# A change to a kernel

A Trainium2 kernel in raw Bass. Each change is traced through the code before it is run; then its result is given, and at the end why.

## The inputs

From the reference program:

~~~python
D_MODEL = 1024
BATCH = 1
SEQ = 256
DEPTH = 1
DEC_BATCH = 8
DEC_SEQ = 1
PAST_LEN = 1024
PAGE_SIZE = 128
HEAD_DIM = 64
NSA_HEADS = 8
NSA_GROUPS = 2
NSA_HPG = NSA_HEADS // NSA_GROUPS
CMP_BLK = 32
CMP_STRIDE = 16
SEL_BLK = 64
N_SEL = 16
WINDOW = 512
MOBA_HEADS = 8
MOBA_BLK = 256
MOBA_TOPK = 3
N_BUCKETS = 32
MAX_DISTANCE = 1024
PEER_HEADS = 8
PEER_N_KEYS = 128
PEER_HALF = 128
PEER_TOPK = 16
N_EXPERTS = PEER_N_KEYS * PEER_N_KEYS
NSA_QB = 64
MOBA_QB = 16
PEER_BLK = 256
DN_ALPHA = (2 * DEPTH) ** 0.25
DN_BETA = (8 * DEPTH) ** -0.25
LN_EPS = 1e-5
NEG = -1e30
SPLIT_SIZES = (NSA_HEADS * HEAD_DIM, 4 * NSA_GROUPS * HEAD_DIM, 2 * NSA_GROUPS * HEAD_DIM,
               3 * NSA_HEADS, MOBA_HEADS * HEAD_DIM, 2 * MOBA_HEADS * HEAD_DIM, 2 * D_MODEL)
N_IN = sum(SPLIT_SIZES)
kernel_name = 'hybrid_nsa_moba_peer_step'
_drawn_inputs = setup_inputs
def setup_inputs(seed: int = 0) -> dict:
    key = jax.random.key(seed)
    ks = jax.random.split(key, 24)
    f32 = jnp.float32
    n_pages = PAST_LEN // PAGE_SIZE
    n_pool = (DEC_BATCH * n_pages * 5) // 4
    win_len = min(WINDOW, PAST_LEN)
    def nrm(k, shape, scale):
        return jax.random.normal(k, shape, f32) * scale
    page_table = jax.random.permutation(ks[5], n_pool)[:DEC_BATCH * n_pages].reshape(DEC_BATCH, n_pages).astype(jnp.int32)
    return {
        'x_prompt': nrm(ks[0], (BATCH, SEQ, D_MODEL), 1.0),
        'x_sample': nrm(ks[1], (DEC_BATCH, DEC_SEQ, D_MODEL), 1.0),
        'cache_nsa': nrm(ks[2], (DEPTH, n_pool, PAGE_SIZE, 4, NSA_GROUPS, HEAD_DIM), 1.0),
        'cache_moba': nrm(ks[3], (DEPTH, n_pool, PAGE_SIZE, 2, MOBA_HEADS, HEAD_DIM), 1.0),
        'state_nsa_win': nrm(ks[4], (DEPTH, DEC_BATCH, win_len, 2, NSA_GROUPS, HEAD_DIM), 1.0),
        'page_table': page_table,
        'w_in': nrm(ks[6], (DEPTH, D_MODEL, N_IN), D_MODEL ** -0.5),
        'nsa_cmp_pe': nrm(ks[7], (DEPTH, 2, CMP_BLK, HEAD_DIM), 0.02),
        'nsa_cmp_w': nrm(ks[8], (DEPTH, 2, CMP_BLK, HEAD_DIM, HEAD_DIM), (CMP_BLK * HEAD_DIM) ** -0.5),
        'w_branch_a': nrm(ks[9], (DEPTH, NSA_HEADS * HEAD_DIM, D_MODEL), (NSA_HEADS * HEAD_DIM) ** -0.5),
        'w_branch_b': nrm(ks[10], (DEPTH, MOBA_HEADS * HEAD_DIM, D_MODEL), (MOBA_HEADS * HEAD_DIM) ** -0.5),
        'w_out': nrm(ks[11], (DEPTH, D_MODEL, D_MODEL), DN_BETA * D_MODEL ** -0.5),
        'ln1_g': 1.0 + nrm(ks[12], (DEPTH, D_MODEL), 0.02),
        'ln1_b': nrm(ks[13], (DEPTH, D_MODEL), 0.02),
        'peer_wq': nrm(ks[14], (DEPTH, D_MODEL, PEER_HEADS * 2 * PEER_HALF), D_MODEL ** -0.5),
        'peer_keys': nrm(ks[15], (DEPTH, PEER_HEADS, 2, PEER_N_KEYS, PEER_HALF), PEER_HALF ** -0.5),
        'peer_u': nrm(ks[16], (DEPTH, N_EXPERTS, D_MODEL), D_MODEL ** -0.5),
        'peer_v': nrm(ks[17], (DEPTH, N_EXPERTS, D_MODEL), DN_BETA),
        'ln2_g': 1.0 + nrm(ks[18], (DEPTH, D_MODEL), 0.02),
        'ln2_b': nrm(ks[19], (DEPTH, D_MODEL), 0.02),
        'rel_bias': nrm(ks[20], (N_BUCKETS, NSA_HEADS + MOBA_HEADS), 0.5),
    }
def setup_inputs(seed=0):
    import zlib
    import numpy as np
    out = dict(_drawn_inputs(seed))
    spreads = {}
    factors = {'nsa_cmp_pe': 3.829, 'ln2_g': 2.91, 'ln2_b': 2.842}
    for name, (base, spread) in spreads.items():
        noise = np.random.default_rng([zlib.crc32(name.encode()), seed]).standard_normal(out[name].shape)
        drawn = base * np.exp(spread * noise) if base else spread * noise
        out[name] = jnp.asarray(drawn.astype(out[name].dtype))
    for name, factor in factors.items():
        out[name] = (out[name] * factor).astype(out[name].dtype)
    return out
~~~

## The kernel

This version passes the check below. Parts that the changes do not touch are left out, as marked.

~~~python
import math
from contextlib import ExitStack
import concourse.bass as bass
from concourse import mybir
F32 = mybir.dt.float32
U32 = mybir.dt.uint32
I32 = mybir.dt.int32
ALU = mybir.AluOpType
ACT = mybir.ActivationFunctionType
AXX = mybir.AxisListType.X
P = 128
D = 1024
KD = D // P
TP = 256
NB = 8
T = TP + NB
HD = 64
NPAIR = 4
# ... lines 19 to 21 left out
NCMP_P = TP // 16 - 1
NCMP_D = PAST // 16 - 1
NEG = -1e30
SCALE = HD ** -0.5
ALPHA = 2.0 ** 0.25
EPS = 1e-5
ROWS = NB * 8
TOPK = 16
NH = 8
T_QA, T_QB, T_KC, T_VC, T_KS, T_VS, T_KW, T_VW, T_KB, T_VB, T_GATE, T_MRG = 0, 4, 8, 9, 10, 11, 12, 13, 14, 18, 22, 23
# ... lines 32 to 43 left out
STRIP = 32
STRIPS = P // STRIP
UNROLL = 2
GROUPS = 8
HEAD_T = 2
SLOTS = 8
TURN_G = SLOTS // UNROLL
TURNS = P // 4 + 1
SAMPLE_TURN = P // 8 + 2 * HEAD_T
# ... lines 53 to 62 left out
C_ID = 0
# ... lines 64 to 82 left out
    slots, before, loads, last, count = [], [], [], {}, {}
# ... lines 84 to 94 left out
        last[slot] = n
# ... lines 96 to 105 left out
class Chain:
    def __init__(self, eng, sem):
        self.eng, self.sem, self.base, self.off = eng, sem, 0, 0
# ... lines 109 to 112 left out
    def loose(self, ins):
        self.off += 1
        ins.then_inc(self.sem, 1)
    def settle(self):
        self.eng.wait_ge(self.sem, self.base + self.off)
    def enter(self, i, per, first=0):
        self.start, self.per = self.base + self.off, per
        self.base, self.off = i * per + (self.start - first * per), 0
# ... lines 121 to 123 left out
def hybrid_layer(nc, a):
    ctx = ExitStack()
    with ctx:
        def sb(name, shape, dt=F32):
            return ctx.enter_context(nc.sbuf_tensor(name, shape, dt))
        def sem(name):
            return ctx.enter_context(nc.semaphore(name))
# ... lines 131 to 136 left out
        big = sb("big", [P, 16384])
        pg_r = sb("pg_r", [P, NPG * PGW])
        ps = ctx.enter_context(nc.psum_tensor("ps", [P, 8, 512], F32))
        kc_p = sb("kc_p", [P, 2, 17])
        vc_pn = sb("vc_pn", [NCMP_P, P])
        gate_n = sb("gate_n", [P, 2, 24])
        ptab = sb("ptab", [1, NB * NPG], I32)
        small = sb("small", [P, 128])
        ident = cst[:, C_ID:C_ID + P]
        feat = feat_r[:, :].rearrange("p (n t) -> p n t", t=T)
        xT = xT_r[:, :].rearrange("p (k t) -> p k t", t=T)
        ct = big[:, :].rearrange("p (a c g i n) -> p a c g i n", c=2, g=2, n=8, i=8)
        bias_p = pg_r[:, 0:4096].rearrange("p (h k) -> p h k", h=16)
        pages = ring[:, PGRING:RING, :].rearrange("p a b -> p (a b)").rearrange("p (g c) -> p g c", g=NPG)
        pages2 = pg_r[:, :].rearrange("p (g c) -> p g c", g=NPG)
        vpages = (pages, pages2)
# ... lines 153 to 159 stand in the diff
        win_v = big[:, 8192:12288].rearrange("p (b c d) -> p b c d", b=NB, c=4)
        win_k = big[:, 12288:16384].rearrange("p (b k) -> p b k", b=NB)
        w_out = [big[:, at:at + 4 * D].rearrange("p (n k) -> p n k", n=4) for at in (8192, 12288)]
        pm = big[:, 0:1025]
        psl = big[0:ROWS, 1025:2050]
        half0 = pg_r[:, 4096:5120].rearrange("p (n k) -> p n k", k=512)
        pw = big[0:ROWS, 2050:2563]
        pc = big[0:ROWS, 2563:2626]
        pTm = big[:, 2626:3138].rearrange("p (g r) -> p g r", r=ROWS)
        pTs = big[:, 3138:3650].rearrange("p (g r) -> p g r", r=ROWS)
        pTw = big[:, 3650:3906].rearrange("p (g r) -> p g r", r=ROWS)
        pTc = big[0:NCMP_D, 3906:3970]
        sel_m = big[:, 3970:4994].rearrange("p (r c) -> p r c", r=2)
        sel_n = big[:, 4994:5250].rearrange("p (r c) -> p r c", r=2)
# ... lines 174 to 180 left out
        o_part = big[:, 7426:7682]
        new_m, own_m, own_n = big[0:NB, 5376:5888], big[0:NB, 5888:6400], big[0:4 * NB, 6400:6528]
        imp, seg, blk = big[0:ROWS, 7682:7745], big[0:ROWS, 7745:7801], big[0:ROWS, 7801:7849]
# ... lines 184 to 188 left out
        vc_dT = big[:, 4608:4608 + NB * NCMP_D]
# ... lines 190 to 192 left out
        qbd_m = xT_r[:, 0:NB * P].rearrange("p (b j r) -> p b j r", b=NB, j=NPAIR)
# ... lines 194 to 233 left out
        uv_rows = big[:, :].rearrange("p (s c) -> p s c", s=SLOTS)
        h_scr = nc.dram_tensor("h_scr", (NB, D), F32).ap()
        g_scr = nc.dram_tensor("g_scr", (NB, P), F32).ap()
        e_scr = nc.dram_tensor("e_scr", (NB, P), U32).ap()
        s_scr = nc.dram_tensor("s_scr", (NB, NH * 256), F32).ap()
        cst_in, pt_in, xT_in, x_in = (sem(n) for n in ("cst_in", "pt_in", "xT_in", "x_in"))
        pe_in = sem("pe_in")
        w_in = [sem(f"w_in{i}") for i in range(RING)]
        w_used = sem("w_used")
        bias_in, biasd_in = sem("bias_in"), sem("biasd_in")
        proj_sb, gates_sb = sem("proj_sb"), sem("gates_sb")
# ... lines 245 to 253 stand in the diff
        kv_used = [sem("kv_used0"), sem("kv_used1")]
        vp_in = [[sem(f"vp_in{s}{q}") for q in range(4)] for s in range(2)]
        vp_used = [sem(f"vp_used{q}") for q in range(4)]
        strips_zero = sem("strips_zero")
        qbd_sb, ez_sb, sd_mm = (sem(n) for n in ("qbd_sb", "ez_sb", "sd_mm"))
        dmax_sb, dexp_sb, imp_rd, imp_mm, pd_sb, pdt_mm, pdt_sb, pnew_mm, pnz_sb = (
            sem(n) for n in ("dmax_sb", "dexp_sb", "imp_rd", "imp_mm", "pd_sb", "pdt_mm", "pdt_sb", "pnew_mm", "pnz_sb"))
        od_mm, od_sb, oc_mm, or_sb, od_T, oTd_sb = (
            sem(n) for n in ("od_mm", "od_sb", "oc_mm", "or_sb", "od_T", "oTd_sb"))
        m_sb, mix_sb, ln_in, h_sb, hT_mm, hT_sb = (
# ... lines 264 to 276 left out
        MRG_EARLY = 2
# ... lines 278 to 286 left out
        dve_own, pool_own, act_own = sem("dve_own"), sem("pool_own"), sem("act_own")
# ... lines 288 to 290 left out
        def load_segment(eng, g, landed):
            page = eng.value_load(ptab[0:1, bass.ds(g, 1)], min_val=0, max_val=79)
            eng.dma_start(big[:, :].rearrange("p (g k) -> p g k", k=2 * PAGE)[:, bass.ds(g, 1), :],
                          a["pack_cmp"][bass.ds(page, 1), :, :].rearrange("a p k -> p a k")).then_inc(landed, 16)
        def load_values(eng, places, b):
# ... lines 296 to 300 left out
            for q in places:
                if b >= 2:
                    eng.wait_ge(vp_used[q], b - 1)
                for g in range(2):
                    page = eng.value_load(ptab[0:1, b * NPG + 2 * q + g:b * NPG + 2 * q + g + 1], min_val=0, max_val=79)
                    eng.dma_start(vpages[b % 2][:, 2 * q + g:2 * q + g + 1, :],
                                  a["pack_kv"][1, bass.ds(page, 1), :, :].rearrange("a p c -> p a c")).then_inc(vp_in[b % 2][q], 16)
        @block.sync
        def _(sp):
# ... lines 310 to 318 left out
            with sp.Fori(1, turns) as it:
                for j in range(RING):
                    sp.wait_ge(w_used, it * RING + (j + 1 - RING))
                    sp.dma_start(ring[:, j:j + 1, :], a["wall"][bass.ds(it * RING + j, 1), :, :].rearrange("a p c -> p a c")
# ... lines 323 to 327 left out
            def load_chunk(which, b, first_page, buf, uses):
                if uses is not None:
                    sp.wait_ge(kv_used[buf], uses)
                for g in range(4):
                    page = sp.value_load(ptab[0:1, bass.ds(b * NPG + (first_page + g), 1)], min_val=0, max_val=79)
                    sp.dma_start(pages[:, buf * 4 + g:buf * 4 + g + 1, :],
                                 a["pack_kv"][which, bass.ds(page, 1), :, :].rearrange("a p c -> p a c")).then_inc(kv_in[buf], 16)
            for half in range(2):
# ... lines 336 to 341 left out
                with sp.Fori(1 - half, NB // 2) as i:
                    for r in range(2):
                        load_chunk(0, i * 2 + r, 4 * half, r, i + NB // 2 * half)
            sp.wait_ge(s_sb_, 4 * NPAIR - 1)
# ... lines 346 to 393 left out
            for n, (out, rows) in enumerate(((a["y_prompt"][0:P, :], x_n[:, 0, :]), (a["y_sample"], x_n[0:NB, 2, :]), (a["y_prompt"][P:TP, :], x_n[:, 1, :]))):
                for c in range(2):
                    sp.wait_ge(y_sb, 2 * n + c + 1)
                    sp.dma_start(out[:, c * 512:(c + 1) * 512], rows[:, c * 512:(c + 1) * 512]).then_inc(out_y, 16)
            sp.wait_ge(out_y, 96)
            sp.wait_ge(out_w, 16)
            sp.wait_ge(out_kv, 16 * 9)
        @block.gpsimd
        def _(pool):
            own = Chain(pool, pool_own)
            pool.dma_start(ptab[:, :], a["page_table"]).then_inc(pt_in, 16)
            pool.dma_start(kcx[:, :, :, TP // 2:], a["peT"]).then_inc(pe_in, 16)
            pool.wait_ge(pt_in, 16)
            with pool.Fori(0, NB * NPG - 2 * (T_MRG // 2)) as g:
# ... lines 408 to 431 stand in the diff
            qm = xT_r[:, 0:NB * P]
            for r in range(2):
                rows = slice(r * HD, (r + 1) * HD)
                for j in range(NPAIR):
                    st = j * STRIP + r
                    own(pool.tensor_scalar(qm[rows, st:st + (P + 2) * 7 + 1:P + 2], feat[rows, T_QB + j, TP:T], SCALE, None, ALU.mult))
                    st = j + 4 * r
# ... lines 439 to 446 stand in the diff
                zero = isinstance(turn, int) and turn == 0
                pool.tensor_copy(idx_r[:, half, :], idx_ap).then_inc(idx_st, 1)
                pool.wait_ge(idx_st, turn + 1)
                pool.sem_inc(idx_go, 1)
                for g in range(TURN_G):
                    if not zero:
                        pool.wait_ge(v_used, turn * SLOTS + (UNROLL * (g + 1) - SLOTS))
                        pool.sem_inc(idx_go, 1)
                    for s in range(UNROLL):
                        slot = g * UNROLL + s
                        if zero and slot in (4, 6):
                            pool.wait_ge(w_used, W_OUT + 4 * (slot // 2 - 1))
                        off = bass.IndirectOffsetOnAxis(ap=idx_r[:, half, slot:slot + 1], axis=0)
                        pool.indirect_dma_start(uv_rows[:, slot, :], None, a["peer_uv"], off).then_inc(uv_in[slot], 16)
            def rows_of_head(tt, h):
                pool.wait_ge(e_sb, found(tt, h))
                pool.sem_inc(idx_go, 1)
                for i in range(HEAD_T):
                    fetch_turn(h * HEAD_T + (turn0(tt, h) + i), i, eidx[:, tt, bass.ds(h * TOPK + i * SLOTS, SLOTS)])
            for tt in range(2):
# ... lines 467 to 471 left out
                with pool.Fori(1 + tt, NH) as h:
                    rows_of_head(tt, h)
        @block.scalar
        def _(act):
            act.sem_inc(proj_sb, 2)
            act.wait_ge(pt_in, 16)
            with act.Fori(0, T_MRG // 2) as i:
                for j in range(2):
                    load_segment(act, i * 2 + (NB * NPG - 2 * (T_MRG // 2) + j), cta_in)
                    act.wait_ge(w_used, i * 2 + (j + 1))
                    nc.scalar.copy(feat[:, bass.ds(i * 2 + j, 1), :], ps[:, j:j + 1, 0:T]).then_inc(proj_sb, 1)
            act.wait_ge(w_used, T_MRG)
            nc.scalar.copy(feat[:, T_GATE, :], ps[:, 0, 0:T]).then_inc(proj_sb, 1)
            act.wait_ge(proj_sb, T_MRG + 2)
            for c in range(2):
                for g in range(2):
                    for r in range(2):
                        nc.scalar.copy(kcx[r * HD:(r + 1) * HD, c, g, 0:TP // 2],
                                       feat[g * HD:(g + 1) * HD, T_KC + c, r:TP:2]).then_inc(kcx_sb, 1)
            for g in range(1, 12, 2):
                if g == 3:
                    nc.scalar.activation(feat[:, T_GATE, :], feat[:, T_GATE, :], ACT.Sigmoid).then_inc(gates_sb, 1)
# ... lines 494 to 501 left out
            for tt in range(2):
                r = slice(tt * P, (tt + 1) * P)
# ... lines 504 to 509 left out
            for c in range(2):
                act.wait_ge(w_used, W_CONV + c + 1)
                for g in range(2):
                    src, dst = slice((1 - g) * HD, (2 - g) * HD), slice(g * HD, (g + 1) * HD)
# ... lines 514 to 517 left out
            def merge_copy(i):
                n = W_MRG + i
                act.wait_ge(w_used, n + 1)
                if i < MRG_AHEAD:
                    nc.scalar.copy(feat[:, T_MRG + i, :], ps[:, MRG_BANK[i], 0:T]).then_inc(proj_sb, 1)
                else:
                    nc.scalar.activation(feat[:, T_MRG + i, :], ps[:, MRG_BANK[i], 0:T], ACT.Sigmoid).then_inc(proj_sb, 1)
            def exps(u, s):
                act.wait_ge(mx_sb, u + 1)
                w = NCMP_P if s == 0 else None
                for t in range(2):
                    for r in range(2):
                        i = t * 2 + r
                        if s == 0:
                            v = s_p[:, 0, i * NCMP_P:(i + 1) * NCMP_P]
                        else:
                            lo = 2 * TP + r * P if t == 0 else r * TP
                            v = s_p[:, s % 2, lo:lo + (P if t == 0 else TP)]
                        nc.scalar.activation(v, v, ACT.Exp, bias=small[:, 8 * (s % 2) + i:8 * (s % 2) + i + 1],
                                             accum_out=small[:, 8 * (s % 2) + 4 + i:8 * (s % 2) + 5 + i]).then_inc(exp_sb, 1)
            def turn(u, s):
                act.wait_ge(tp_mm, u + 1)
                n = 384 if s else 256
                rows = P if s else NCMP_P
                nc.scalar.copy(pT[0:rows, 0:n], ps[0:rows, 2, 0:n]).then_inc(pt_a, 1)
# ... lines 543 to 550 left out
            with act.Fori(0, NPAIR - 1) as j:
                body(j, False)
            body(NPAIR - 1, True)
            done = MRG_EARLY
            for i, v in enumerate((pc, pm, psl, pw)):
                for _ in range(EXP_AFTER[i]):
                    merge_copy(done)
                    done += 1
                act.wait_ge(dmax_sb, i + 1)
                rows = P if i == 1 else ROWS
                nc.scalar.activation(v, v, ACT.Exp, bias=small[0:rows, 32 + i:33 + i],
                                     accum_out=small[0:rows, 36 + i:37 + i]).then_inc(dexp_sb, 1)
            for i in range(done, MRG_AHEAD):
                merge_copy(i)
            act.wait_ge(proj_sb, T_MRG + 2 + MRG_AHEAD)
            nc.scalar.activation(feat[:, T_MRG:T_MRG + MRG_AHEAD, :], feat[:, T_MRG:T_MRG + MRG_AHEAD, :], ACT.Sigmoid).then_inc(mgate_sb, 1)
# ... lines 567 to 587 left out
            def first_scores(n):
                act.wait_ge(sc0_mm, n + 1)
                at = rest[:, n, :] if n < 2 else early[:, n, :] if n < 8 else scores[:, n * P:(n + 1) * P]
                nc.scalar.copy(at, ps[:, 2 + n % 2, 0:P]).then_inc(sc0_sb, 1)
# ... lines 592 to 605 left out
            def weights(g, q, weight_of, sample=False):
# ... lines 607 to 614 left out
                for s in range(UNROLL):
                    out, src = (diag[:, q, s, 0:NB], cst[:, C_KRED:C_KRED + NB]) if sample else (diag[:, q, s, :], ident)
                    nc.scalar.activation(out, src, ACT.Copy, scale=wts[:, q, s:s + 1]).then_inc(diag_sb, 1)
            def head_group(tt, h, q):
# ... lines 619 to 625 left out
                weights(h * GROUPS + (TURN_G * turn0(tt, h) + q), kept(tt, h, q),
                        lambda s: gk[:, tt, bass.ds(h * TOPK + (q * UNROLL + s), 1)])
            def heads(tt, lo, hi):
                with act.Fori(lo, hi) as h:
# ... lines 630 to 689 left out
        def _(pe):
            mm, tp = nc.tensor.matmul, nc.tensor.transpose
            pe.wait_ge(xT_in, 16)
            def proj_body(it, tiles):
                for j in range(tiles):
                    pe.wait_ge(w_in[j], it * 16 + 16)
                    pe.wait_ge(proj_sb, it * RING + (j + 1))
                    for k in range(KD):
                        last = mm(ps[:, j % 2, 0:T], ring[:, j, k * P:(k + 1) * P], xT[:, k, :], start=(k == 0), stop=(k == KD - 1))
                    last.then_inc(w_used, 1)
            full = T_MRG // RING
            with pe.Fori(0, full) as it:
# ... lines 702 to 705 left out
            def rows_of_keys(g):
# ... lines 707 to 709 left out
                for i in range(n):
                    t = KV0 + (g % 4) * 4 + i
                    if g < 8:
                        last = tp(ps[:, 2 + g % 2, i * P:(i + 1) * P], feat[:, t, (g // 4) * P:(g // 4 + 1) * P], ident)
                    else:
                        last = tp(ps[0:NB, 2 + g % 2, i * P:(i + 1) * P], feat[:, t, TP:T], ident)
# ... lines 716 to 721 left out
            for c in range(2):
# ... lines 723 to 726 left out
                for i in range(8):
                    w = ring[:, W_SLOT[n], i * P:(i + 1) * P]
                    for g in range(2):
                        mm(ps[:, 4 + 2 * c + g, :].rearrange("p (a n) -> p a n", n=8), w, ct[:, :, c, g, i, :], start=(i == 0), stop=(i == 7))
                    if c == 0 and i == 0:
                        pe.wait_ge(kcx_sb, 8)
                    last = mm(ps[:, 1 + c, 0:36].rearrange("p (g n) -> p g n", g=2), w,
# ... lines 734 to 737 left out
                    if c == 0 and i == 5:
                        pe.wait_ge(gates_sb, 1)
                        for tt in range(2):
                            gate = tp(ps[:, 0, tt * P:(tt + 1) * P], feat[:, T_GATE, tt * P:(tt + 1) * P], ident)
                        gate.then_inc(kvt_mm, 1)
                last.then_inc(w_used, 1)
            def merge_gate(i):
                n = W_MRG + i
                pe.wait_ge(w_in[W_SLOT[n]], 16 * W_LOADS[n])
                if i == MRG_EARLY:
                    pe.wait_ge(xT_in, 32)
                if i >= 2:
                    pe.wait_ge(proj_sb, T_MRG + 2 + (i - 1))
                for k in range(KD):
                    last = mm(ps[:, MRG_BANK[i], 0:T], ring[:, W_SLOT[n], k * P:(k + 1) * P], (xT if i < MRG_EARLY else xT2)[:, k, :],
                              start=(k == 0), stop=(k == KD - 1))
                last.then_inc(w_used, 1)
            pe.wait_ge(kvt_a, 6)
            merge_gate(0)
            pe.wait_ge(comp_sb, 6)
            pe.wait_ge(kvt_v, 6)
            pe.wait_ge(kvt_a, 6)
            tp(ps[0:NCMP_P, 1, 0:P], kc_p[:, 1, 0:NCMP_P], ident)
            for b in range(NB):
                last = tp(ps[0:NCMP_D, 4 + b // 4, (b % 4) * P:(b % 4 + 1) * P], vc_dT[:, b * NCMP_D:(b + 1) * NCMP_D], ident)
            last.then_inc(vct_mm, 1)
            def keys(s, j):
                if s == 0:
# ... lines 766 to 788 stand in the diff
                buf = s_p[:, s % 2, :]
                if s == 0:
                    for t in range(2):
                        for r in range(2):
                            i = t * 2 + r
                            last = tp(ps[0:NCMP_P, 2 + r, t * P:(t + 1) * P], buf[:, i * NCMP_P:(i + 1) * NCMP_P], ident)
                else:
                    for r in range(2):
                        for c in range(2):
                            tp(ps[:, 2 + r, c * P:(c + 1) * P], buf[:, r * TP + c * P:r * TP + (c + 1) * P], ident)
                        last = tp(ps[:, 2 + r, 2 * P:3 * P], buf[:, 2 * TP + r * P:2 * TP + (r + 1) * P], ident)
                last.then_inc(tp_mm, 1)
            def values(u, j, s):
                pe.wait_ge(pt_a, u + 1)
                pe.wait_ge(pt_v, u + 1)
                if u:
                    pe.wait_ge(o_sb, u)
                out = ps[:, 4, :]
                for r in range(2):
                    hs = slice(r * HD, (r + 1) * HD)
                    if s == 0:
                        for t in range(2):
                            last = mm(out[:, (t * 2 + r) * HD:(t * 2 + r + 1) * HD], pT[0:NCMP_P, r * 256 + t * P:r * 256 + (t + 1) * P],
                                      vc_pn[:, hs], start=True, stop=True)
                        continue
                    v = lambda c: kv_n[:, c, {1: T_VS, 2: T_VW, 3: T_VB + j}[s] - KV0, hs]
                    o1 = out[:, (2 + r) * HD:(3 + r) * HD]
                    mm(o1, pT[:, r * 384:r * 384 + P], v(0), start=True, stop=False)
                    mm(o1, pT[:, r * 384 + P:r * 384 + 2 * P], v(1), start=False, stop=True)
                    last = mm(out[:, r * HD:(r + 1) * HD], pT[:, r * 384 + 2 * P:r * 384 + 3 * P], v(0), start=True, stop=True)
                last.then_inc(pv_mm, 1)
            def decode_scores(c):
# ... lines 821 to 828 left out
                for j in range(NPAIR):
                    strip = slice(j * STRIP, (j + 1) * STRIP)
                    mm(ps[strip, (5, 7)[half], :], qbd_m[:, b, j, :], chunk[:, :, j * P:(j + 1) * P], start=f, stop=l, tile_position=(0, j * STRIP))
                at = b // 4 * STRIP
                mm(ps[at:at + STRIP, (6, 5)[half], :], qbd_a[:, b, at:at + STRIP], chunk[:, :, 512:640], start=b % 4 == 0, stop=b % 4 == 3,
                   tile_position=(0, at)).then_inc(kv_used[c % 2], 1)
# ... lines 835 to 838 left out
            for u in range(4 * NPAIR):
                if u + 1 < 4 * NPAIR:
# ... lines 841 to 845 left out
            pe.wait_ge(o_sb, 4 * NPAIR)
            for g in range(4):
                tt, c0 = divmod(g * 4, 8)
                for i in range(4):
                    last = tp(ps[:, g, i * P:(i + 1) * P],
                              o_n[:, tt, 2 * (c0 + i):2 * (c0 + i) + 2, :].rearrange("p h d -> p (h d)"), ident)
# ... lines 852 to 854 left out
            for b, at in halves:
                mm(ps[at:at + STRIP, 4, 0:NCMP_D], qbd_a[:, b, at:at + STRIP], kc_dk[:, b * NCMP_D:(b + 1) * NCMP_D], start=b % 4 == 0, stop=b % 4 == 3,
                   tile_position=(0, at))
            pe.wait_ge(ez_sb, 1)
            mm(ps[:, 4, 64:65], ez[:, 2 * ROWS:], cst[:, C_ONE:C_ONE + 1], start=True, stop=True)
            for i in (1, 2):
                mm(ps[0:ROWS, 4, 64 + i:65 + i], ez[:, (i - 1) * ROWS:i * ROWS], cst[:, C_ONE:C_ONE + 1], start=True, stop=True)
            mm(ps[0:ROWS, 4, 72:75], gz[:, :], cst[0:24, C_B24:C_B24 + 3], start=True, stop=True).then_inc(sd_mm, 1)
            pe.wait_ge(winpg_in, 32)
            for b, at in halves:
                last = mm(ps[at:at + STRIP, 6, :], qbd_a[:, b, at:at + STRIP], win_k[:, b, :], start=b % 4 == 0, stop=b % 4 == 3, tile_position=(0, at))
# ... lines 866 to 868 left out
            mm(ps[0:ROWS, 2, 0:NCMP_D], cst[0:ROWS, C_GSUM:C_GSUM + ROWS], pc, start=True, stop=True).then_inc(imp_mm, 1)
# ... lines 870 to 874 left out
            for g in range(NPG):
                tp(ps[:, 7 * (g // 4), (g % 4) * P:(g % 4 + 1) * P], pm[:, g * P:(g + 1) * P], ident)
                tp(ps[:, 2, g * ROWS:(g + 1) * ROWS], psl[:, g * P:(g + 1) * P], cst[0:ROWS, 0:ROWS])
            for g in range(4):
                tp(ps[:, 6, g * ROWS:(g + 1) * ROWS], pw[:, g * P:(g + 1) * P], cst[0:ROWS, 0:ROWS])
            mm(ps[0:NB, 6, 320:328], cst[:, C_SELM:C_SELM + 8], small[:, 64:72], start=True, stop=True)
            mm(ps[0:NB, 6, 328:344], cst[0:ROWS, C_SELB:C_SELB + 8], small[0:ROWS, 72:88], start=True, stop=True).then_inc(pnew_mm, 1)
            tp(ps[0:NCMP_D, 6, 256:320], pc, cst[0:ROWS, 0:ROWS]).then_inc(pdt_mm, 1)
# ... lines 883 to 886 left out
            def add_own(b):
                pe.wait_ge(od_sb, b + 1)
                mm(ps[0:4 * NB, 2, 0:P], cst[:, C_ZJ + 28 - 4 * b:C_ZJ + 60 - 4 * b], sel_n[:, b % 2, :], start=b == 0, stop=b == NB - 1)
                mm(ps[0:NB, 3, :], cst[:, C_ZE + 7 - b:C_ZE + 15 - b], sel_m[:, b % 2, :], start=b == 0, stop=b == NB - 1).then_inc(oc_mm, 1)
                if b == 0:
                    for at, t in ((0, T_VS), (2, T_VW)):
                        for g in range(2):
                            mm(ps[0:4 * NB, 2, g * HD:(g + 1) * HD], pnz[:, at + g, :], smp_n[:, t - KV0, g * HD:(g + 1) * HD], start=False, stop=False)
                    mm(ps[0:NB, 3, :], ident[0:NB, 0:NB], new_m, start=False, stop=False)
            for b in range(NB):
                rb = slice(b * 8, (b + 1) * 8)
                moba, nsa = 4 + 2 * (b % 2), 5 + 2 * (b % 2)
                strip = [slice(k * STRIP, k * STRIP + 8) for k in range(STRIPS)]
# ... lines 900 to 904 left out
                for first in range(0, NPG, STRIPS):
                    for k in range(STRIPS):
                        g = first + k
                        if g % 2 == 0:
                            pe.wait_ge(vp_in[b % 2][g // 2], 32 * (b // 2 + 1))
                        mm(ps[strip[k], moba, :], pTm[:, g, rb], held[:, g, 0:512], start=first == 0, stop=first > 0, tile_position=(0, k * STRIP))
                    for k in range(STRIPS):
                        g = first + k
                        x = mm(ps[strip[k], nsa, 0:P], pTs[:, g, rb], held[:, g, 512:640], start=first == 0, stop=False, tile_position=(0, k * STRIP))
                        if g % 2 == 1:
                            x.then_inc(vp_used[g // 2], 1)
                for k in range(STRIPS):
                    mm(ps[strip[k], nsa, 0:P], pTw[:, k, rb], win_v[:, b, k, :], start=False, stop=k > 0, tile_position=(0, k * STRIP))
                on = ps[strip[0], nsa, 0:P]
                mm(on, pTc[:, rb], vc_dn[:, b, :], start=False, stop=True).then_inc(od_mm, 1)
# ... lines 920 to 926 left out
            def branch(n, cols, bank, done):
                w = W_BRANCH + n
                for m in range(2):
                    for k in range(4):
                        last = mm(ps[:, bank + m, cols], ring[:, W_SLOT[w], (m * 4 + k) * P:(m * 4 + k + 1) * P], oT[:, m * 4 + k, cols],
                                  start=(k == 0), stop=(k == 3))
                last.then_inc(done, 1)
            first, others = slice(0, P), slice(P, T)
            for n in range(8):
# ... lines 936 to 939 left out
                branch(n, first, 4 + 2 * (n % 2), brt_mm)
            pe.wait_ge(or_sb, 1)
            tp(ps[:, 2, 256:256 + 4 * NB], own_n, ident[0:4 * NB, 0:4 * NB])
            for j in range(NPAIR):
                last = tp(ps[:, 2, 288 + j * NB:288 + (j + 1) * NB], own_m[:, j * P:(j + 1) * P], ident[0:NB, 0:NB])
            last.then_inc(od_T, 1)
            pe.wait_ge(m0_sb, 8)
            for c in range(2):
                pe.wait_ge(wo_in[c], 16)
                for k in range(KD):
                    last = mm(ps[:, c, :], mT[:, k, first], w_out[c][:, :, k * P:(k + 1) * P], start=(k == 0), stop=(k == KD - 1))
                last.then_inc(out0_mm, 1)
            def rows_to_features(tt):
                r = P if tt < 2 else NB
                pe.wait_ge(nrm_sb, tt + 1)
                for half in range(2):
                    for i in range(4):
                        k = half * 4 + i
                        last = tp(ps[:, (0, 6, 0)[tt] + half, i * P:i * P + r], x_n[0:r, tt, k * P:(k + 1) * P], ident[0:r, 0:r])
                last.then_inc(hT_mm, 1)
            def features_times(n, cols, done):
                w = W_Q + n
                for k in range(KD):
                    last = mm(ps[:, n % 2, cols], ring[:, W_SLOT[w], k * P:(k + 1) * P], xT[:, k, cols], start=(k == 0), stop=(k == KD - 1))
                last.then_inc(done, 1)
            def keys_of(n):
                return keysT[n // 8][:, n % 8, :]
            def first_query(n):
# ... lines 968 to 971 left out
                features_times(n, first, q0_mm)
            def first_keys(n):
# ... lines 974 to 976 left out
                mm(ps[:, 2 + n % 2, first], qT2[:, n % 2, first], keys_of(n), start=True, stop=True).then_inc(sc0_mm, 1)
# ... lines 978 to 1006 left out
            def mix_rows(n):
# ... lines 1008 to 1010 left out
                for tt in (1, 2):
                    r = P if tt < 2 else NB
                    last = tp(ps[0:r, 2 + n % 2, tt * P:(tt + 1) * P], mixT[:, n % 2, (tt - 1) * P:(tt - 1) * P + r], ident)
                last.then_inc(mixt_mm, 1)
            for n in range(8):
                if n >= 2:
                    pe.wait_ge(mixt_sb, n - 1)
                for k in range(KD):
                    last = mm(ps[:, n % 2, others], w_out[n // 4][:, n % 4, k * P:(k + 1) * P], mT[:, k, others], start=(k == 0), stop=(k == KD - 1))
# ... lines 1020 to 1030 left out
            def other_keys(n):
# ... lines 1032 to 1034 left out
                for tt in (1, 2):
                    r = P if tt < 2 else NB
                    last = mm(ps[0:r, 2 + n % 2, tt * P:(tt + 1) * P], qT2[:, n % 2, tt * P:tt * P + r], keys_of(n), start=True, stop=True)
                last.then_inc(sc_mm, 1)
            def residual(tt):
                for c in range(2):
                    if tt < 2:
                        mm(ps[:, 4 + 2 * tt + c, :], alpha_id, x_n[:, tt, c * 512:(c + 1) * 512], start=True, stop=False)
                    else:
                        mm(ps[0:NB, c, :], alpha_id[0:NB, 0:NB], x_n[0:NB, 2, c * 512:(c + 1) * 512], start=True, stop=False)
            def add_row(tt, at, slot, c, stop):
                row = uv_rows[:, slot, D + c * 512:D + (c + 1) * 512]
                if tt < 2:
                    return mm(ps[:, 4 + 2 * tt + c, :], at, row, start=False, stop=stop)
                return mm(ps[0:NB, c, :], at, row, start=False, stop=stop)
# ... lines 1050 to 1065 left out
            def add_last_rows():
                pe.wait_ge(diag_sb, SLOTS * TURNS)
                at = kept(1, 7, GROUPS - 1)
                for s in range(UNROLL):
                    last = add_row(1, diag[:, at, s, :], SLOTS - UNROLL + s, 0, s == UNROLL - 1)
                last.then_inc(sum0_mm, 1)
                for s in range(UNROLL):
                    add_row(1, diag[:, at, s, :], SLOTS - UNROLL + s, 1, s == UNROLL - 1).then_inc(v_used, 1)
            pe.wait_ge(h_sb, 1)
            residual(0)
            for g in range(ITEM_HEADS * GROUPS):
# ... lines 1077 to 1085 left out
                if g - 1 in FIRST_AT:
                    pe.wait_ge(sc_sb, 2 * sum(at < g - 1 for at in OTHERS_AT))
                    first_keys(FIRST_AT[g - 1])
                if g - 1 in OTHERS_AT:
                    pe.wait_ge(sc0_sb, 4 + sum(at < g - 1 for at in FIRST_AT))
                    other_keys(OTHERS_AT[g - 1])
                if g in FIRST_AT:
                    pe.wait_ge(q_sb, sum(at < g for at in OTHERS_AT))
                    first_query(FIRST_AT[g])
                if g in OTHERS_AT:
                    pe.wait_ge(q0_sb, 4 + sum(at < g for at in FIRST_AT))
# ... lines 1097 to 1102 left out
            with pe.Fori(ITEM_HEADS, 7) as h:
# ... lines 1104 to 1111 left out
            with pe.Fori(2, 7) as h:
# ... lines 1113 to 1118 left out
        def _(dve):
            own = Chain(dve, dve_own)
            v = nc.vector
            TT, TS, STT = v.tensor_tensor, v.tensor_scalar, v.scalar_tensor_tensor
# ... lines 1123 to 1132 left out
            own(v.memset(bc_keep[:, 0:NCMP_P * 8], NEG))
            blocks = bc_keep[:, :].rearrange("p (t n h) -> p t h n", t=2, h=8)
            own.loose(v.tensor_copy(blocks[:, 0, :, 0:7], bias_p[:, 0:8, P + 31:TP:16]))
            own(v.tensor_copy(blocks[:, 1, :, :], bias_p[:, 0:8, 31:TP:16]))
            for r in range(2):
                rows = slice(r * HD, (r + 1) * HD)
                def put(i):
                    return ez[rows, (i - 1) * ROWS:i * ROWS].rearrange("p (b h) -> p h b", h=8)
                q = lambda t: feat[rows, t:t + 4, TP:T]
                own.loose(STT(ez[rows, 2 * ROWS:].rearrange("p (j b r) -> p j b r", j=NPAIR, r=2)[:, :, 0:NB, r], q(T_QB), SCALE,
                              feat[rows, T_KB:T_KB + 4, TP:T], ALU.mult, ALU.mult))
                for i, t in ((1, T_KS), (2, T_KW)):
                    own.loose(STT(put(i)[:, 4 * r:4 * r + 4, :], q(T_QA), SCALE,
                        feat[rows, t:t + 1, TP:T].broadcast_to([HD, 4, NB]), ALU.mult, ALU.mult))
            own.loose(TT(gz[:, :].rearrange("p (b h) -> p b h", h=8), feat[0:24, T_GATE, TP:T].unsqueeze(2).broadcast_to([24, NB, 8]),
                   cst[0:24, C_M24:C_M24 + 8].unsqueeze(1).broadcast_to([24, NB, 8]), ALU.mult))
            own.settle()
            v.engine_nop().then_inc(ez_sb, 1)
            for c in range(2):
                dve.wait_ge(csh_sb, 4 * (c + 1))
                half = [slice(g * HD, (g + 1) * HD) for g in range(2)]
                for g in range(2):
                    own.loose(TT(kc_p[half[g], c, :], ps[half[g], 1 + c, 19 * g:19 * g + 17], other_p[half[g], c, :], ALU.add))
                own.settle()
                for g in range(2):
                    dst = (kc_dk[:, :], vc_dT)[c].rearrange("p (b n) -> p b n", b=NB)
                    STT(dst[half[g]], ps[half[g], 4 + 2 * c + g, :].rearrange("p (b n) -> p b n", b=NB)[:, :, g:g + NCMP_D],
                        kc_p[half[g], c, 16:17], other[half[g], c, :, :], ALU.add, ALU.add).then_inc(comp_sb, 1)
                own(TS(kc_p[:, c, 0:NCMP_P], kc_p[:, c, 0:NCMP_P], kc_p[:, c, 16:17], None, ALU.add))
                v.engine_nop().then_inc(comp_sb, 1)
            dve.wait_ge(vct_mm, 1)
            own.loose(v.tensor_copy(vc_pn[:, :], ps[0:NCMP_P, 1, 0:P]))
            for i in range(2):
                own.loose(v.tensor_copy(vc_dn[:, 4 * i:4 * i + 4, :].rearrange("p b c -> p (b c)"), ps[0:NCMP_D, 4 + i, :]))
            own.settle()
            v.engine_nop().then_inc(vct_sb, 1)
            dve.wait_ge(bias_in, 16)
            def add_bias(u, j, s):
# ... lines 1171 to 1182 stand in the diff
                    v.engine_nop().then_inc(s_sb_, 1)
# ... lines 1184 to 1192 stand in the diff
                    v.tensor_reduce(mx[:, 0:2], buf[:, 512:768].rearrange("p (i n) -> p i n", i=2), AXX, ALU.max, negate=True).then_inc(mx_sb, 1)
                    v.engine_nop().then_inc(s_sb_, 1)
            def weigh(u, j, s):
                b = s % 2
                dve.wait_ge(tp_mm, u + 1)
                n = 384 if s else 256
                rows = P if s else NCMP_P
                v.tensor_copy(pT[0:rows, n:2 * n], ps[0:rows, 3, 0:n]).then_inc(pt_v, 1)
                dve.wait_ge(exp_sb, u * 4 + 4)
                if u:
                    dve.wait_ge(o_sb, u)
# ... lines 1204 to 1210 left out
                if s < 3:
                    own(TT(wt.rearrange("p (t r) -> p t r", t=2), wt.rearrange("p (t r) -> p t r", t=2),
                           gate_n[:, :, bass.ds(j * 6 + s, 4)][:, :, 0:4:3], ALU.mult))
                dve.wait_ge(pv_mm, u + 1)
                out = o_n[:, :, bass.ds(j * 2 + (8 if s == 3 else 0), 2), :]
                src = ps[:, 4, 0:256].rearrange("p (t r d) -> p t r d", t=2, r=2)
                wb = wt.rearrange("p (t r) -> p t r", t=2).unsqueeze(3).broadcast_to([P, 2, 2, HD])
                if s in (0, 3):
                    TT(out, src, wb, ALU.mult).then_inc(o_sb, 1)
                else:
                    own(TT(o_part[:, :].rearrange("p (t r d) -> p t r d", t=2, r=2), src, wb, ALU.mult))
                    TT(out, out, o_part[:, :].rearrange("p (t r d) -> p t r d", t=2, r=2), ALU.add).then_inc(o_sb, 1)
            def key_half(half):
                dve.wait_ge(kv_used[1], 4 * (half + 1))
                lo = slice(half * 512, (half + 1) * 512)
# ... lines 1226 to 1236 left out
            for u in range(4 * NPAIR):
                if u + 1 < 4 * NPAIR:
# ... lines 1239 to 1259 left out
            def drop_one(rows, score, n, mask, tmp):
                own(v.tensor_reduce(small[0:rows, 44:45], score, AXX, ALU.min))
                own(TS(tmp, score, small[0:rows, 44:45], None, ALU.is_equal))
                own(TT(tmp, tmp, cst[0:rows, C_IDX + 1:C_IDX + 1 + n], ALU.mult))
                own(v.tensor_reduce(small[0:rows, 45:46], tmp, AXX, ALU.max))
                own(TS(mask, cst[0:rows, C_IDX + 1:C_IDX + 1 + n], small[0:rows, 45:46], NEG, ALU.is_equal, ALU.mult))
# ... lines 1266 to 1310 left out
            for half in range(2):
                to = pTm[:, 4 * half:4 * half + 4, :].rearrange("p g (b j r) -> p g b j r", b=NB, j=NPAIR)
                of = ps[:, 7 * half, :].rearrange("p (g j b r) -> p g j b r", g=4, j=NPAIR, r=2)
                for j in range(NPAIR):
# ... lines 1315 to 1322 left out
            own.loose(TT(new_m.rearrange("p (m d) -> p m d", m=8), smp_n[:, T_VB - KV0:T_VB - KV0 + 4, :].rearrange("p n (r d) -> p (n r) d", r=2),
               sm[0:NB, 96:104].unsqueeze(2).broadcast_to([NB, 8, HD]), ALU.mult))
# ... lines 1325 to 1344 left out
            first, others = slice(0, P), slice(P, T)
            def gate_sum(n, cols, bank, done):
                own.loose(TT(mT[:, n, cols], ps[:, bank, cols], feat[:, T_MRG + n, cols], ALU.mult))
                own.loose(TT(mtmp[:, cols], ps[:, bank + 1, cols], feat[:, T_MRG + 8 + n, cols], ALU.mult))
                own.settle()
                own(TT(mT[:, n, cols], mT[:, n, cols], mtmp[:, cols], ALU.add))
                dve.sem_inc(done, 1)
            for n in range(8):
                dve.wait_ge(brt_mm, n + 1)
                gate_sum(n, first, 4 + 2 * (n % 2), m0_sb)
            dve.wait_ge(od_T, 1)
            own.loose(v.tensor_copy(oT[:, 0:4, TP:T], ps[:, 2, 256:256 + 4 * NB].rearrange("p (b k) -> p k b", k=4)))
            own.loose(v.tensor_copy(oT[:, 4:8, TP:T], ps[:, 2, 288:288 + 4 * NB].rearrange("p (k b) -> p k b", b=NB)))
# ... lines 1358 to 1365 left out
            for c in range(2):
                half = slice(c * 512, (c + 1) * 512)
                dve.wait_ge(out0_mm, c + 1)
                own(STT(x_n[:, 0, half], x_n[:, 0, half], ALPHA, ps[:, c, :], ALU.mult, ALU.add))
# ... lines 1370 to 1383 left out
            def mix_others(lo, hi):
                for n in range(lo, hi):
                    dve.wait_ge(mixt_mm, n + 1)
                    cols = slice(n * P, (n + 1) * P)
                    own.loose(STT(x_n[:, 1, cols], x_n[:, 1, cols], ALPHA, ps[:, 2 + n % 2, P:2 * P], ALU.mult, ALU.add))
                    own.loose(STT(x_n[0:NB, 2, cols], x_n[0:NB, 2, cols], ALPHA, ps[0:NB, 2 + n % 2, 2 * P:3 * P], ALU.mult, ALU.add))
# ... lines 1390 to 1414 left out
            def layer_norm(tt, src, summed):
# ... lines 1416 to 1423 left out
                own.loose(STT(xr, src, stats[0:r, 12:13], ln_rows[0:r, 2, :], ALU.subtract, ALU.mult))
# ... lines 1425 to 1427 left out
                for c in range(2):
                    half = slice(c * 512, (c + 1) * 512)
                    STT(xr[:, half], xr[:, half], stats[0:r, 14:15], ln_rows[0:r, 3, half], ALU.mult, ALU.add).then_inc(y_sb, 1)
            def find(tt, h, part):
# ... lines 1432 to 1444 left out
                if part == 0:
# ... lines 1446 to 1449 left out
                    elif tt or not isinstance(h, int) or h:
                        own(v.tensor_copy(rest[0:r, :, :].rearrange("p c k -> p (c k)"), scores[0:r, bass.ds(h * 256 + tt * 2048, 256)]))
# ... lines 1452 to 1474 left out
                else:
# ... lines 1476 to 1486 left out
                    own(STT(ea[0:r], ea[0:r], 128.0, eb[0:r], ALU.mult, ALU.add))
                    own(v.tensor_copy(eidx[0:r, tt, bass.ds(h * TOPK, TOPK)], ea[0:r]))
                    dve.sem_inc(e_sb, 1)
            def normalise(tt, h, count):
# ... lines 1491 to 1493 left out
                own(TS(gk[0:r, tt, bass.ds(h * TOPK, TOPK)], bexp[0:r, c, :], gsum[0:r, c:c + 1], None, ALU.mult))
# ... lines 1495 to 1567 left out
            at = own.base + own.off
# ... lines 1569 to 1576 left out
            at = own.base + own.off
            steady(1, 0)
            per = own.base + own.off - at
            def tile_out(tt):
                src = ps[0:NB, 0:2, :] if tt == 2 else ps[:, 4 + 2 * tt:6 + 2 * tt, :]
                done = (v_used, SLOTS * (P // 8, TURNS, SAMPLE_TURN + 1)[tt])
# ... lines 1583 to 1631 left out
def kernel(**inputs):
# ... lines 1633 to 1670 left out
    rows = np.where(away < 0, 32, bucket(np, np.maximum(away, 0)))
# ... lines 1672 to 1703 left out
~~~

## The check

Each version is built for the chip and then run in the instruction-level simulator with its race detector on. The run must end, and the outputs must be finite and agree with the reference within bounds. A version can fail by a data race, a semaphore race, a deadlock, NaN or inf, wrong values, a read of memory that it has not written, or a refusal by the build. The simulator fills memory that was never written with NaN and refuses most reads of bytes that still belong to an earlier tile.

## Change 1, to the kernel above

~~~diff
--- before.py
+++ after.py
@@ -153,7 +153,6 @@
         xT2_flat = feat_r[:, T_KC * T:(T_KC + KD) * T]
         xT2 = xT2_flat.rearrange("p (k t) -> p k t", t=T)
         o_n = big[:, 0:2048].rearrange("p (t h d) -> p t h d", t=2, h=16)
-        qz = big[:, 2048:3072].rearrange("p (m r t) -> p m r t", m=2, r=2)
         s_p = big[:, 3072:4608].rearrange("p (r c) -> p r c", r=2)
         pT = big[:, 4608:5376]
         biasd = big[:, 5376:7426].rearrange("p (m k) -> p m k", m=2)
@@ -245,9 +244,8 @@
         kvt_mm, kvt_v, kvt_a = sem("kvt_mm"), sem("kvt_v"), sem("kvt_a")
         ct_in, cta_in, kcx_sb, comp_sb, vct_mm, vct_sb = (
             sem(n) for n in ("ct_in", "cta_in", "kcx_sb", "comp_sb", "vct_mm", "vct_sb"))
-        qza_sb, qzb_sb, qk_mm, s_sb_, mx_sb, exp_sb, tp_mm, pt_v, pt_a, pv_mm, o_sb = (
-            sem(n) for n in ("qza_sb", "qzb_sb", "qk_mm", "s_sb", "mx_sb", "exp_sb", "tp_mm", "pt_v", "pt_a", "pv_mm", "o_sb"))
-        qz_zero = sem("qz_zero")
+        qk_mm, s_sb_, mx_sb, exp_sb, tp_mm, pt_v, pt_a, pv_mm, o_sb = (
+            sem(n) for n in ("qk_mm", "s_sb", "mx_sb", "exp_sb", "tp_mm", "pt_v", "pt_a", "pv_mm", "o_sb"))
         oT_mm, oT_v = sem("oT_mm"), sem("oT_v")
         winpg_in = sem("winpg_in")
         kv_in = [sem("kv_in0"), sem("kv_in1")]
@@ -408,24 +406,11 @@
                 load_segment(pool, g, ct_in)
             pool.dma_start(bias_p, a["bias_p"].rearrange("p (h k) -> p h k", h=16)).then_inc(bias_in, 16)
             pool.wait_ge(w_used, W_MRG)
-            pool.memset(qz[:, :, :, :], 0.0).then_inc(qz_zero, 1)
             pool.dma_start(biasd, a["bias_d"].rearrange("p (m k) -> p m k", m=2)).then_inc(biasd_in, 16)
             pool.dma_start(win_k, a["win_kT"].rearrange("b p k -> p b k")).then_inc(winpg_in, 16)
             pool.dma_start(win_v, a["win_vr"].rearrange("b p c -> p b c")).then_inc(winpg_in, 16)
-            pool.wait_ge(qz_zero, 1)
-            def stage_q(j, first):
-                for m, tile in ((0, T_QA), (1, T_QB)):
-                    done = (qza_sb, qzb_sb)[m]
-                    if not first:
-                        pool.wait_ge(qk_mm, j * 4 + (m - 1))
-                    for r in range(2):
-                        pool.tensor_copy(qz[r * HD:(r + 1) * HD, m:m + 1, r, :],
-                                         feat[r * HD:(r + 1) * HD, bass.ds(j + tile, 1), 0:TP]).then_inc(done, 1)
             pool.wait_ge(proj_sb, T_MRG + 2)
-            stage_q(0, True)
             pool.wait_ge(vct_sb, 1)
-            pool.wait_ge(qza_sb, 2)
-            pool.wait_ge(qzb_sb, 2)
             pool.wait_ge(w_used, W_MRG + MRG_EARLY)
             own(pool.memset(xT_r[:, :], 0.0))
             own(pool.memset(qa_r[:, :], 0.0))
@@ -439,8 +424,6 @@
                     own(pool.tensor_scalar(qa_r[rows, st:st + 72 * 7 + 1:72], feat[rows, T_QA + j, TP:T], SCALE, None, ALU.mult))
             own.settle()
             pool.engine_nop().then_inc(qbd_sb, 1)
-            with pool.Fori(1, NPAIR) as j:
-                stage_q(j, False)
             for b in range(NB):
                 load_values(pool, (1, 3), b)
             def fetch_turn(turn, half, idx_ap):
@@ -766,23 +749,15 @@
                     return kc_p[:, 0, 0:NCMP_P]
                 return feat[:, {1: T_KS, 2: T_KW, 3: T_KB + j}[s], 0:TP]
             def scores(u, j, s):
-                if s == 0:
-                    pe.wait_ge(qza_sb, j * 2 + 2)
-                if s == 3:
-                    pe.wait_ge(qzb_sb, j * 2 + 2)
                 if u:
                     pe.wait_ge(s_sb_, u)
                 k = keys(s, j)
-                bank = 0
-                for r in range(2):
-                    q = qz[:, 1 if s == 3 else 0, r, :]
-                    if s == 0:
-                        for t in range(2):
-                            i = t * 2 + r
-                            last = mm(ps[:, bank, i * NCMP_P:(i + 1) * NCMP_P], q[:, t * P:(t + 1) * P], k, start=True, stop=True)
-                    else:
-                        mm(ps[:, bank, r * TP:(r + 1) * TP], q[:, P:TP], k, start=True, stop=True)
-                        last = mm(ps[:, bank + 1, r * P:(r + 1) * P], q[:, 0:P], k[:, 0:P], start=True, stop=True)
+                q = feat[:, (T_QB if s == 3 else T_QA) + j, 0:TP]
+                parts = [(0, 0, NCMP_P), (1, NCMP_P, NCMP_P)] if s == 0 else [(1, 0, TP), (0, TP, P)]
+                for t, at, n in parts:
+                    for r in range(2):
+                        rows = slice(r * HD, (r + 1) * HD)
+                        last = mm(ps[:, r, at:at + n], q[rows, t * P:(t + 1) * P], k[rows, 0:n], start=True, stop=True, tile_position=(r * HD, 0))
                 last.then_inc(qk_mm, 1)
             def rows_to_columns(u, s):
                 pe.wait_ge(exp_sb, u * 4 + 4)
@@ -1171,12 +1146,12 @@
                 dve.wait_ge(qk_mm, u + 1)
                 if u > 1:
                     dve.wait_ge(tp_mm, u - 1)
-                bank, b = 0, s % 2
+                b = s % 2
                 buf, mx = s_p[:, b, :], small[:, 8 * b:8 * b + 4]
                 if s == 0:
                     for t in range(2):
                         own.loose(STT(buf[:, t * 30:(t + 1) * 30].rearrange("p (r n) -> p r n", r=2),
-                            ps[:, bank, t * 30:(t + 1) * 30].rearrange("p (r n) -> p r n", r=2), SCALE,
+                            ps[:, 0:2, t * NCMP_P:(t + 1) * NCMP_P], SCALE,
                             bc_keep[:, :].rearrange("p (t n h) -> p t h n", t=2, h=8)[:, t, bass.ds(j * 2, 2), :], ALU.mult, ALU.add))
                     own.settle()
                     v.tensor_reduce(mx, buf[:, 0:60].rearrange("p (i n) -> p i n", i=4), AXX, ALU.max, negate=True).then_inc(mx_sb, 1)
@@ -1184,9 +1159,9 @@
                 else:
                     h0 = j * 2 + (8 if s == 3 else 0)
                     bias = bias_p[:, bass.ds(h0, 2), :]
-                    own.loose(STT(buf[:, 0:512].rearrange("p (r k) -> p r k", r=2), ps[:, bank, :].rearrange("p (r k) -> p r k", r=2), SCALE,
+                    own.loose(STT(buf[:, 0:512].rearrange("p (r k) -> p r k", r=2), ps[:, 0:2, 0:TP], SCALE,
                         bias, ALU.mult, ALU.add))
-                    own.loose(STT(buf[:, 512:768].rearrange("p (r k) -> p r k", r=2), ps[:, bank + 1, 0:256].rearrange("p (r k) -> p r k", r=2), SCALE,
+                    own.loose(STT(buf[:, 512:768].rearrange("p (r k) -> p r k", r=2), ps[:, 0:2, TP:TP + P], SCALE,
                         bias_p[:, bass.ds(h0, 2), P:TP], ALU.mult, ALU.add))
                     own.settle()
                     own(v.tensor_reduce(mx[:, 2:4], buf[:, 0:512].rearrange("p (i n) -> p i n", i=2), AXX, ALU.max, negate=True))
~~~

### Trace

1. Hunks in order.
 - Hunk 1 drops `qz`, big columns 2048 to 3071.
 - Hunk 2 drops semaphores `qza_sb`, `qzb_sb`, `qz_zero`.
 - Hunk 3 drops Pool's memset of `qz`, `stage_q(0, True)` and the two waits on its result.
 - Hunk 4 drops the `stage_q` loop for j = 1..3, ahead of `load_values`.
 - Hunk 5 makes PE read `feat` as q, with 64-row matmuls at `tile_position=(r*HD, 0)`. Head r goes to PSUM bank r; the PE waits on `qza_sb`/`qzb_sb` go.
 - Hunks 6 and 7 make DVE read banks 0 and 1 as `ps[:, 0:2, ...]`.

2. Is the product the same? The old q half was filled by `qz[r * HD:(r + 1) * HD, m:m + 1, r, :]` from the same `feat` rows, zeros elsewhere. Contracting 128 rows with 64 zero rows equals contracting the 64 live rows. For r = 1 both operands start at partition 64, and `tile_position=(64, 0)` matches. The Trainium skill (tensor engine) asks that the row position match the operands' start partition, at 0/32/64/96. The output starts at partition 0, so the column position 0 fits. Values and legality close here.

3. Indices. For s = 0, `parts` is (0, 0, 15), (1, 15, 15): each bank holds columns 0..29. DVE reads `t * NCMP_P` onward for both banks, shape [128, 2, 15], into `buf[:, t*30:(t+1)*30]`, ordered t, r, n as before. For s = 1..3, t = 1 fills columns 0..255 and t = 0 fills 256..383. DVE reads `0:TP` into 0..511 and `TP:TP + P` into 512..767. A bank has 512 columns, so 384 fits. Every column read was written.

4. Can starts in one bank destroy each other? Each matmul has `start=True, stop=True`, so no accumulation remains open. The start clears bits, not data. The later part leaves the earlier part's columns intact.

5. Do the two row tiles collide? The Trainium skill (PSUM) states that different row tiles may not write one bank at the same time. Here r = 0 writes bank 0 and r = 1 bank 1 in every unit, so this pair is separated. Matmuls also complete in program order by the tensor engine page, so `last.then_inc(qk_mm, 1)` on an r = 1 matmul covers the r = 0 ones.

6. Is `feat` complete when PE reads it, now that the Pool wait is gone? ACT starts `proj_sb` at 2, adds 22 in its loop (11 trips of 2) and 1 for the gate: 25 = T_MRG + 2. ACT waits for that before its `kcx` copies. PE waits for `pe.wait_ge(kcx_sb, 8)` before the compression matmuls end, hence before scores. Tiles T_QA..T_QB+3 (0 to 7) are therefore ordered. `kc_p` comes under `pe.wait_ge(comp_sb, 6)`.

7. Does anything overwrite q later? `xT2` lies at tiles 8 to 15, outside 0 to 7. Printed `merge_copy` writes tile 23 and up. Aliases in the omitted declarations are not visible.

8. Removed waits elsewhere. All printed waits on the three dropped semaphores go with their increments, so no orphan is left. Pool now reaches `load_values(pool, (1, 3), b)` without the `qk_mm` waits of `stage_q`. The last of those asked only for `qk_mm` of 12, not the end of unit 15, so it never protected the page buffers to the end of the scores. The first lines of `load_values` are left out, so its own guards cannot be checked.

9. Steady reuse of banks 0 and 1. At u = 1, PE waits `s_sb_` ≥ 1; DVE increments it after `own.settle()`, so the reads of unit 0 are done. At u = 8 the wait is 8, and at u = 15 it is 15. The same chain covers them, with both banks read before the settle. These trips close.

10. First trip, u = 0, s = 0: `if u:` skips the wait, and the removed `qza_sb` wait leaves no wait inside `scores`. The old version of this trip wrote bank 0 only (`bank = 0`, columns 0..59). The new one writes bank 1 as well, columns 0..29 over all 128 partitions. What is bank 1 holding?

11. Just before, PE issues `tp(ps[0:NCMP_P, 1, 0:P], kc_p[:, 1, 0:NCMP_P], ident)`, then the eight transposes into banks 4 and 5, and increments `vct_mm`. DVE then runs `own.loose(v.tensor_copy(vc_pn[:, :], ps[0:NCMP_P, 1, 0:P]))` and the two `vc_dn` copies, and only then raises `vct_sb`. So bank 1, partitions 0..14, columns 0..127 is live until that copy has read it. Unit 0 overwrites columns 0..29 of those partitions.

12. What orders that overwrite after the read? PE's printed waits before it are `kvt_a`, `comp_sb` and `kvt_v`, all met before the transpose is issued. No printed PE line waits on `vct_sb`. The old pair was harmless without one: scores(0) used bank 0, and `values` reads `vc_pn` behind `pt_v`, which DVE issues after its own `vct_sb`.

13. Could a derived semaphore supply the order? Pool waits `vct_sb` before the memsets and later raises `qbd_sb`; a PE wait on that would close it. Four lines between `decode_scores` and the u loop, which hold the first `scores` call, are left out. `qbd_sb` is needed by the decode matmuls, which read `qbd_m` and `qbd_a`, not by the prompt scores. Pool reaches it only after `w_used` W_MRG + 2, so after PE's second merge gate. Whether that wait precedes the first scores call is not visible; nothing printed requires it to.

14. Correcting a possible reading of step 6: `kcx_sb` and `comp_sb` order the inputs only. They precede the bank 1 transpose and say nothing of its evacuation. If no omitted wait intervenes, the matmul write and the VectorE read share bank 1, quadrant 0. That is a memory race, and a bank collision by the PSUM page.

15. Weighing. Shapes, product, row positions, `feat` ordering and the later trips close. The first-met fault is unit 0's new write to bank 1 against DVE's copy into `vc_pn`, with no printed order between them. The forecast is a data race, held back by the four unseen lines that could order it through `qbd_sb`.

Verdict before the run: it fails with a data race (chance of passing: 36 in 100).

### Result

The version failed with a data race.

~~~text
PsumBankConflict: PSUM bank conflict (core 0): DVE READ(ps) and the earlier PE WRITE(ps) both use PSUM bank 1, partitions 0-31, and nothing orders them: the earlier instruction is PE instruction #297 and engine DVE is only synchronized with PE instructions through #293.
Prior Instruction I-4364 :  PE Matmult out=[dt.float32@ps_set+527:[[4096, 128], [1, 15]]] in=[dt.float32@kc_p_set+2176:[[34, 64], [1, 15]], dt.float32@feat_r_set+659072:[[10296, 64], [1, 128]]] start_tensor_calc=True stop_tensor_calc=True tile_size=(64, 128) tile_position=(64, 0)  update:S[qk_mm]++1
Current Instruction I-6734 : DVE TensorCopy wait:S[vct_mm]>=1 out=[dt.float32@vc_pn_set:[[128, 15], [1, 128]]] in=[dt.float32@ps_set+512:[[4096, 15], [1, 128]]]  update:S[dve_own]++1
~~~

## Trying a fix

Steps 10 to 14 found this. PE instruction #297 is unit 0's r = 1 matmul into `ps` bank 1, and the DVE copy into `vc_pn` reads partitions 0-14 there. DVE has seen PE only through #293. `vct_sb` must precede the unit's first matmul.

~~~diff
--- before.py
+++ after.py
@@ -752,4 +752,6 @@
                 if u:
                     pe.wait_ge(s_sb_, u)
+                else:
+                    pe.wait_ge(vct_sb, 1)
                 k = keys(s, j)
                 q = feat[:, (T_QB if s == 3 else T_QA) + j, 0:TP]
~~~

DVE raises `vct_sb` only after `own.settle()`, so bank 1 has been read before unit 0 writes it. Later units inherit that order from the queue. No deadlock is visible: `vct_mm` comes earlier in PE's queue, and DVE needs nothing from unit 0 for these copies. The remaining risk is a hidden second fault, such as a left-out merge gate that uses bank 1, or a left-out guard of `load_values` that relied on Pool's dropped waits. A pass is the likelier outcome. Chance of passing: 83 in 100.

The patched version passed the check.

The run confirms that the wait on `vct_sb` removes the conflict and that no second fault shows; the patched version was not run on a chip. It cures the fault. It gives up the overlap of unit 0's matmuls with the `vc_pn` and `vc_dn` copies. "`vct_sb` must precede the unit's first matmul" is too strong: the first matmul has r = 0 and writes bank 0, so the first r = 1 matmul is what needs it.

## Why change 1 failed

Within a 32-partition quadrant, a PSUM bank that one engine reads may be written again by another engine only behind its last reader, and the first trip of a loop has no earlier trip to wait for. `dve.wait_ge(vct_mm, 1)` puts the copy after the transposes and does nothing to hold PE back. Before the change, the first rewrite of bank 1 in the printed lines was at u = 1, behind `s_sb_` of 1, which DVE raises after the copy.

A chip could be harmed: the PSUM page says a TensorE write and a VectorE read in one bank and quadrant at the same time raise `PSUM_COLLISION`. A matmul finishing first would also overwrite transposed values.

The trace in hindsight. The forecast was right, and steps 10 to 12 decided it. Step 13 left open whether the four left-out lines after `decode_scores` order the pair through `qbd_sb`; the result settles that nothing there does. Step 8's doubt about the unseen start of `load_values` was not met by the failing run, which stopped earlier; the patched version has the same lines and drew no complaint. The same holds for step 7's unseen aliases of `feat`.

To carry over. When a change spreads a matmul's output over another PSUM bank, check the loop's first trip, where the reuse wait is skipped, against the last reader of that bank before the loop.
